# A change to a kernel

A Trainium2 kernel in raw Bass. Each change is traced through the code before it is run; then its result is given, and at the end why.

## The inputs

From the reference program:

~~~python
D_MODEL = 2048
BATCH = 1
SEQ = 256
DEPTH = 1
DEC_BATCH = 8
DEC_SEQ = 8
PAST_LEN = 2048
PAGE_SIZE = 128
D_MIX = 2 * D_MODEL
D_SSM = D_MIX // 2
D_CONV = D_MIX - D_SSM
SSD_HEAD_DIM = 64
SSD_HEADS = D_SSM // SSD_HEAD_DIM
SSD_GROUPS = 4
SSD_REP = SSD_HEADS // SSD_GROUPS
SSD_STATE = 128
SSD_CONV_W = 4
SSD_CHUNK = 128
D_XBC = D_SSM + 2 * SSD_GROUPS * SSD_STATE
CONF_CONV_W = 31
D_FF = 4 * D_MODEL
Z_END = D_SSM
XBC_END = Z_END + D_XBC
DT_END = XBC_END + SSD_HEADS
N_IN = DT_END + 2 * D_CONV
EPS = 1e-6
kernel_name = "hymba_ssd_conformer_sandwich_decoder_step"
_drawn_inputs = setup_inputs
def setup_inputs(seed: int = 0) -> dict:
    key = jax.random.key(seed)
    ks = jax.random.split(key, 24)
    nrm = lambda k, s, sc: jax.random.normal(k, s, jnp.float32) * sc
    dt0 = jnp.exp(jax.random.uniform(ks[8], (DEPTH, SSD_HEADS), jnp.float32) * (math.log(0.1) - math.log(0.001)) + math.log(0.001))
    dt_bias = dt0 + jnp.log(-jnp.expm1(-dt0))
    a_log = jnp.log(jax.random.uniform(ks[9], (DEPTH, SSD_HEADS), jnp.float32, 1.0, 16.0))
    return {
        "x_prompt": nrm(ks[0], (BATCH, SEQ, D_MODEL), 1.0),
        "x_sample": nrm(ks[1], (DEC_BATCH, DEC_SEQ, D_MODEL), 1.0),
        "state_ssm": nrm(ks[2], (DEPTH, DEC_BATCH, SSD_HEADS, SSD_HEAD_DIM, SSD_STATE), 0.3),
        "state_ssd_conv": nrm(ks[3], (DEPTH, DEC_BATCH, SSD_CONV_W - 1, D_XBC), 1.0),
        "state_conformer_conv": nrm(ks[4], (DEPTH, DEC_BATCH, CONF_CONV_W - 1, D_CONV), 0.5),
        "w_in": nrm(ks[5], (DEPTH, D_MODEL, N_IN), D_MODEL ** -0.5),
        "ssd_conv_w": nrm(ks[6], (DEPTH, SSD_CONV_W, D_XBC), SSD_CONV_W ** -0.5),
        "ssd_conv_b": nrm(ks[7], (DEPTH, D_XBC), 0.02),
        "dt_bias": dt_bias,
        "a_log": a_log,
        "d_skip": 1.0 + nrm(ks[10], (DEPTH, SSD_HEADS), 0.1),
        "ssd_norm_w": 1.0 + nrm(ks[11], (DEPTH, D_SSM), 0.05),
        "conf_conv_w": nrm(ks[12], (DEPTH, CONF_CONV_W, D_CONV), CONF_CONV_W ** -0.5),
        "conf_conv_b": nrm(ks[13], (DEPTH, D_CONV), 0.02),
        "conf_norm_w": 1.0 + nrm(ks[14], (DEPTH, D_CONV), 0.05),
        "conf_norm_b": nrm(ks[15], (DEPTH, D_CONV), 0.02),
        "w_out": nrm(ks[16], (DEPTH, D_MIX, D_MODEL), D_MIX ** -0.5),
        "norm_pre_mix": 1.0 + nrm(ks[17], (DEPTH, D_MODEL), 0.05),
        "norm_post_mix": 1.0 + nrm(ks[18], (DEPTH, D_MODEL), 0.05),
        "norm_pre_mlp": 1.0 + nrm(ks[19], (DEPTH, D_MODEL), 0.05),
        "norm_post_mlp": 1.0 + nrm(ks[20], (DEPTH, D_MODEL), 0.05),
        "w_up": nrm(ks[21], (DEPTH, D_MODEL, D_FF), D_MODEL ** -0.5),
        "w_down": nrm(ks[22], (DEPTH, D_FF, D_MODEL), D_FF ** -0.5),
    }
def setup_inputs(seed=0):
    import zlib
    import numpy as np
    out = dict(_drawn_inputs(seed))
    spreads = {}
    factors = {'conf_conv_b': 3.335, 'conf_norm_b': 6.93}
    for name, (base, spread) in spreads.items():
        noise = np.random.default_rng([zlib.crc32(name.encode()), seed]).standard_normal(out[name].shape)
        drawn = base * np.exp(spread * noise) if base else spread * noise
        out[name] = __import__('jax').numpy.asarray(drawn.astype(out[name].dtype))
    for name, factor in factors.items():
        out[name] = (out[name] * factor).astype(out[name].dtype)
    return out
~~~

## The kernel

This version passes the check below. Parts that the changes do not touch are left out, as marked.

~~~python
from contextlib import ExitStack
import numpy as np
import concourse.bass as bass
from concourse import mybir
F32 = mybir.dt.float32
F32R = mybir.dt.float32r
BF16 = mybir.dt.bfloat16
ALU = mybir.AluOpType
ACT = mybir.ActivationFunctionType
ds = bass.ds
P = 128
D = 2048
NT = D // P
SEQ = 256
NB, DS = 8, 8
TOK = SEQ + NB * DS
HEADS, HD, GROUPS, STATE = 32, 64, 4, 128
D_XBC = D + 2 * GROUPS * STATE
NX = D_XBC // P
# ... lines 20 to 24 left out
PEXT = HALO + SEQ
SEXT = HALO + DS
VLEN = PEXT + NB * SEXT
XPEXT = XHALO + SEQ
XSEXT = XHALO + DS
XLEN = XPEXT + NB * XSEXT
VNEW = HALO + NB * DS
# ... lines 32 to 59 left out
def build(nc, x_prompt, x_sample, state_ssm, state_ssd_conv, state_conf, w_in, ssd_conv_w, ssd_conv_b,
# ... lines 61 to 63 left out
    with ExitStack() as ctx:
# ... lines 65 to 87 left out
        xb = place("xb", [P, NX, TOK], at=ar + NT * VLEN)
# ... lines 89 to 109 left out
        h0t = place("h0t", [P, NB, P], at=sc + 2816)
# ... lines 111 to 163 left out
        hts = place("hts", [P, P], at=sm + 3904)
        ysum = place("ysum", [P, TOK], at=sm + 4032)
        gss = place("gss", [P, GROUPS, TOK], at=sm + 4352)
# ... lines 167 to 180 left out
        ps = ctx.enter_context(nc.psum_tensor("ps", [P, 8, 512], F32))
# ... lines 182 to 218 left out
        xtile_trans, xd_ready, seg_done, exp_done, mixw_done = (
            sem("xtile_trans"), sem("xd_ready"), sem("seg_done"), sem("exp_done"),
            sem("mixw_done"))
        h0_in = [sem("h0_in0"), sem("h0_in1")]
        h0_trans, h0t_ready, pstart_done, hts_ready = (
            sem("h0_trans"), sem("h0t_ready"), sem("pstart_done"), sem("hts_ready"))
        selt_ready, cb_masked, span_done = sem("selt_ready"), sem("cb_masked"), sem("span_done")
        ecb_mm, ecb_ready, st_done, hnew_done, pst_done, y_done, y_read, g_done = (
            sem("ecb_mm"), sem("ecb_ready"), sem("st_done"), sem("hnew_done"), sem("pst_done"),
            sem("y_done"), sem("y_read"), sem("g_done"))
# ... lines 229 to 264 left out
        def _(sp):
            sp.dma_start(xn[0:NB * DS, 2, :], x_sample.rearrange("b s d -> (b s) d")).then_inc(x_in[2], 16)
# ... lines 267 to 344 left out
        def _(pool):
# ... lines 346 to 365 left out
            third = seqs(mtri[:, SEQ:TOK])
            v = st.inc(pool.affine_select(out=third, in_=third, compare_op=ALU.is_ge, fill=0.0, base=64,
                                          pattern=[[DS, NB], [1, DS]], channel_multiplier=-1))
            pool.wait_ge(pool_step, v)
            pool.affine_select(out=third, in_=third, compare_op=ALU.is_ge, fill=0.0, base=-64,
                               pattern=[[-DS, NB], [0, DS]], channel_multiplier=1)
# ... lines 372 to 376 left out
            v = st.inc(pool.affine_select(out=blk[:], in_=blk[:], compare_op=ALU.is_ge, fill=0.0, base=-64,
                                          pattern=[[-DS, NB]], channel_multiplier=1))
            pool.wait_ge(pool_step, v)
            pool.affine_select(out=blk[:], in_=blk[:], compare_op=ALU.is_ge, fill=0.0, base=64 + DS - 1,
                               pattern=[[DS, NB]], channel_multiplier=-1).then_inc(consts, 1)
# ... lines 382 to 394 left out
            def gather_v(i):
# ... lines 396 to 399 left out
                pool.tensor_copy(vst[:, :, 0:HALO], v_prompt(2 * i, 2, SEQ, PEXT))
# ... lines 401 to 403 left out
            def store_v(i):
                pool.wait_ge(vtok_ready, i + 1)
                pool.dma_start(p_cc[0, 0, :, ds(256 * i, 256)], vtok[0:HALO, :]).then_inc(vout, 16)
                pool.dma_start(s_cc[0, :, HALO - DS:HALO, ds(256 * i, 256)], vtok[HALO:VNEW, :]
                               ).then_inc(vout, 16)
            def sum_tile(j):
# ... lines 410 to 412 left out
                pool.tensor_tensor(msum[:, 0:SEQ], msum[:, 0:SEQ], vx[:, j, 0:SEQ], ALU.add)
                st.inc(pool.tensor_tensor(seqs(msum[:, SEQ:TOK]), seqs(msum[:, SEQ:TOK]),
                                          v_sample1(j, 0, DS), ALU.add))
# ... lines 416 to 441 left out
            pool.dma_start(s_cc[0, :, 0:HALO - DS, :], state_conf[0, :, DS:HALO, :]).then_inc(old_rows, 16)
# ... lines 443 to 552 left out
        def _(act):
# ... lines 554 to 557 left out
            def split(pair, kq, width=256):
# ... lines 559 to 561 left out
                act.activation(whi[:, kq, :, 0:width], raw[:, kq, :, 0:width], ACT.Copy).then_inc(hi_done, 1)
# ... lines 563 to 567 left out
            for r, c in enumerate((2, 0, 1)):
                n = P if c < 2 else NB * DS
# ... lines 570 to 577 left out
                if r == 0:
                    act.wait_ge(pmx_trans, 1)
                    act.activation(pmx[:], ps[:, 4, 480:480 + NT], ACT.Copy).then_inc(pmx_done, 1)
# ... lines 581 to 585 left out
            def first_halves(h):
                if h == 0:
                    act.wait_ge(raw_ready[0], 16)
                act.activation(whi[:, 0, 2 * h:2 * h + 2, :], raw[:, 0, 2 * h:2 * h + 2, :], ACT.Copy
                               ).then_inc(first_hi if h == 0 else hi_done, 1)
            def x_hi(t):
                act.activation(ahi[:, t, :], ps[:, 4 + t % 4, 0:TOK], ACT.Copy, scale=pmx[:, t:t + 1]
                               ).then_inc(ahi_done, 1)
            def x_keep(t):
                act.activation(xt0[:, t, :], ps[:, 4 + t % 4, 0:TOK], ACT.Copy).then_inc(x_copied, 1)
# ... lines 596 to 615 left out
            def conv_states(batch):
                act.wait_ge(xt_stored, 16)
                act.wait_ge(dt_mm, 1)
                for t in range(2 * batch, 2 * batch + 2):
                    act.wait_ge(cst_trans, t + 1)
                    act.activation(v_sample1(t, 0, HALO), ps[:, 7 - 3 * (t % 2), 0:NB * HALO].rearrange(
                        "p (b j) -> p b j", b=NB), ACT.Copy).then_inc(cst_done, 1)
            def xconv_states(h):
                act.wait_ge(sst_trans, h + 1)
                act.activation(xs[:, 12 * h:12 * h + 12, :], ps[:, 5, 0:288].rearrange("p (t r) -> p t r", t=12),
                               ACT.Copy).then_inc(sst_done, 1)
            def dt_part(c):
# ... lines 628 to 640 left out
                if c == 7:
                    act.wait_ge(dt_trans, 1)
                    act.activation(tcol[:], ps[:, 4, 0:288].rearrange("p (c r) -> p c r", c=3), ACT.Copy
# ... lines 644 to 649 left out
            def v_rows(i):
# ... lines 651 to 653 left out
                act.activation(vtok[:], ps[0:VNEW, 5, 0:256], ACT.Copy).then_inc(vtok_ready, 1)
            def conv_begin(j):
# ... lines 656 to 658 left out
                act.activation(vacc()[:, 0:SEQ], vx[:, j, k:k + SEQ], ACT.Identity, scale=w, bias=b)
                act.activation(seqs(vacc()[:, SEQ:TOK]), v_sample1(j, k, k + DS), ACT.Identity, scale=w,
# ... lines 661 to 686 left out
            act.activation(par[:, :, R_CONV:R_CONV + TAPS].rearrange("p t r -> p r t"),
                           ps[:, 5, 0:TAPS * NT].rearrange("p (r t) -> p r t", t=NT), ACT.Copy)
            act.activation(par[:, :, R_VEC:NROW].rearrange("p t r -> p r t"),
                           ps[:, 6, 0:P].rearrange("p (r t) -> p r t", t=NT), ACT.Copy)
            act.activation(sw[:].rearrange("p t r -> p r t"),
                           ps[:, 6, P:P + (XTAPS + 1) * NX].rearrange("p (r t) -> p r t", t=NX), ACT.Copy
                           ).then_inc(par_done, 1)
            act.wait_ge(dt_mm, 1)
            act.activation(dsum[:], ps[:, 4, 0:TOK], ACT.Copy).then_inc(dt_copied, 1)
# ... lines 696 to 699 left out
            def xbc_evac(i, p):
# ... lines 701 to 706 left out
                act.activation(buf[:, :, :, 0:XHALO],
                               xs[:, ds(4 * i + 2 * p, 2), :].rearrange("p n (b j) -> p n b j", b=NB), ACT.Copy)
                act.activation(xe[:, p, :, XHALO:XPEXT], ps[:, 2 * p:2 * p + 2, 0:SEQ], ACT.Copy)
                act.activation(buf[:, :, :, XHALO:XSEXT],
                               ps[:, 2 * p:2 * p + 2, SEQ:TOK].rearrange("p n (b j) -> p n b j", b=NB),
                               ACT.Copy).then_inc(read_act, 1)
# ... lines 713 to 718 left out
            def xbc_silu(i, p):
                act.wait_ge(xconv_done, 2 * i + p + 1)
                for n in range(2):
                    t = 4 * i + 2 * p + n
                    act.activation(xb[:, t, 0:SEQ], xacc(n)[:, 0:SEQ], ACT.Silu)
                    last = act.activation(seqs(xb[:, t, SEQ:TOK]), seqs(xacc(n)[:, XPEXT:XLEN])[:, :, 0:DS],
                                          ACT.Silu)
                last.then_inc(xb_done, 1)
            def x_rows(i):
# ... lines 728 to 730 left out
                act.activation(xtok[:], ps[0:XNEW, 5, :], ACT.Copy).then_inc(xtok_ready, 1)
# ... lines 732 to 769 left out
            def square_group(gg):
                act.wait_ge(cent_done, gg + 1)
                if gg == 3:
                    act.wait_ge(sq_added, 1)
                buf = sqb[gg if gg < 3 else 1]
                act.activation(buf[:, :, 0:SEQ], v_prompt(4 * gg, 4, 0, SEQ), ACT.Square)
                for n in range(4):
                    last = act.activation(seqs(buf[:, n, SEQ:TOK]), v_sample1(4 * gg + n, 0, DS), ACT.Square)
                last.then_inc(sq_ready, 1)
            z(0)
            with act.Fori(1, 3) as i:
                z(i)
            def conf_silu(gg):
                act.wait_ge(cn_done, gg + 1)
                for t in range(4 * gg, 4 * gg + 4):
                    w, b = par[:, t, R_NW:R_NW + 1], par[:, t, R_NB:R_NB + 1]
                    tile = cf[:, t, :]
                    last = act.activation(tile, tile, ACT.Silu, bias=b, scale=w)
                last.then_inc(silu_done, 1)
            act.wait_ge(vout, 2 * 16 * 8)
            act.wait_ge(xout, 2 * 16 * 6)
            for c in range(8):
                ahead(Q_Z, 3, c)
                if c == 2:
                    square_group(0)
                    square_group(1)
                if c == 3:
                    square_group(2)
                    square_group(3)
                    expect_root()
                if c == 5:
                    act.wait_ge(sq_used, 1)
                    root(rb[:], ps[:, 5, 0:TOK])
                if c == 6:
                    z_silu(3, 0)
            conf_silu(0)
            conf_silu(1)
            z_silu(3, 1)
            conf_silu(2)
            def b_rows(transposed):
                act.activation(bts[64:P, :], transposed, ACT.Copy)
                act.activation(bthi[64:P, :], transposed, ACT.Copy).then_inc(bts_ready, 1)
            def b_masked(i):
                act.wait_ge(bts_ready, i)
                for b in range(NB):
                    last = act.activation(bq[i % 2][64:P, b, :], bts[64:P, :], ACT.Copy, scale=blk[64:P, b:b + 1])
                last.then_inc(bq_ready, 1)
            def b_low(i):
                act.wait_ge(btlo_done, i)
                for b in range(NB):
                    own = slice(64 + 32 * (b // 4), 96 + 32 * (b // 4))
                    last = act.activation(bq[i % 2][32:64, b, :], btlo[own, :], ACT.Copy, scale=blk[own, b:b + 1])
                last.then_inc(bq_ready, 1)
            def b_high(i):
                act.wait_ge(bq_ready, 3 * i - 2)
                for h in range(2):
                    own = slice(64 + 32 * h, 96 + 32 * h)
                    last = act.activation(bq[i % 2][0:32, 4 * h:4 * h + 4, :],
                                          bq[i % 2][own, 4 * h:4 * h + 4, :].bitcast(F32), ACT.Copy)
                last.then_inc(bq_ready, 1)
            def load_h0(T, slot):
                act.dma_start(h0[:, slot], state_ssm[0].rearrange("b (t e) p n -> (e p) t b n", e=2)[:, T]
                              ).then_inc(h0_in[slot], 16)
            def store_h(T):
                act.wait_ge(hnew_done, T + 1)
                act.dma_start(s_ssm[0].rearrange("b (t e) p n -> (e p) t b n", e=2)[:, T], hout[:]
                              ).then_inc(hout_out, 16)
# ... lines 837 to 849 stand in the diff
                act.wait_ge(gn_mm, g + 1)
                act.activation(gss[:, g, :], ps[:, 5, 0:TOK], ACT.Copy).then_inc(gn_kept, 1)
            def gate_root(g):
                act.wait_ge(gn_kept, g + 1)
                act.activation(gss[:, g, :], gss[:, g, :], ACT.Sqrt, bias=eps[:, 0:1], scale=float(GROUPS)
                               ).then_inc(rooted, 1)
            def gate_hi(g):
                act.wait_ge(gn_done, g + 1)
                for t in range(4 * g, 4 * g + 4):
                    act.activation(ghi[:, t, :], zg[:, t, :], ACT.Copy, scale=par[:, t, R_SSD:R_SSD + 1]
                                   ).then_inc(ghi_done, 1)
            def wc(i, final=False):
                for j in range(4):
                    T = 4 * i + j
                    first = isinstance(i, int) and i == 0 and j == 0
                    ahead(Q_WC, i, 2 * j)
                    if not first:
                        ahead(Q_WC, i, 2 * j + 1)
                    if j == 0:
                        act.wait_ge(bt_trans, i + 1)
                        act.activation(btok[:], ps[:, 4, 0:384].rearrange("p (c n) -> p c n", c=3), ACT.Copy
                                       ).then_inc(btok_ready, 1)
                    if first:
# ... lines 873 to 879 stand in the diff
                        for h in range(2):
                            act.activation(xq[h][64:P, :], xdd[64:P, 2, :], ACT.Copy).then_inc(xhi_done, 1)
                    act.wait_ge(h0_trans, T + 1)
                    act.activation(h0t[:, 0:4, :], ps[:, 6, :].rearrange("p (b n) -> p b n", b=4), ACT.Copy)
                    act.activation(h0t[:, 4:8, :], ps[:, 7, :].rearrange("p (b n) -> p b n", b=4), ACT.Copy
                                   ).then_inc(h0t_ready, 1)
                    if i:
                        act.wait_ge(xhi_done, 2 * T - 6)
                        for h in range(2):
                            last = act.activation(xq[h][32:64, :], xdd[64 + 32 * h:96 + 32 * h, 2, :], ACT.Copy)
                        last.then_inc(xq_ready, 1)
                    if not first:
                        act.wait_ge(hnew_done, T)
                    if not (final and j == 3):
                        load_h0(T + 1, (j + 1) % 2)
                    if j == 0 and i >= 2:
                        gate_hi(i - 2)
                    if j == 1 and i >= 1:
# ... lines 898 to 910 stand in the diff
                    if j % 2:
                        p = j // 2
                        act.wait_ge(weights_used, 4 * (Q_WC + 2 * i + p) + 4)
                        act.activation(mix[:, ds(4 * i + 2 * p, 2), :], gemm_bank(0), ACT.Copy
                                       ).then_inc(read_act, 1)
                    if j == 1 and i >= 1:
                        gate_root(i - 1)
                    if j == 2 and i < 3:
                        b_masked(i + 1)
                    if j == 3 and i < 3:
                        b_low(i + 1)
                        b_high(i + 1)
                    store_h(T)
            act.wait_ge(dt_ready, 1)
            act.wait_ge(xb_done, 12)
            act.wait_ge(msum_done, 1)
            load_h0(0, 0)
            act.wait_ge(cn_done, 4)
            for i in range(3):
                wc(i)
            wc(3, final=True)
            ahead(Q_WS, 0, 0)
            gate_hi(2)
            for c in range(1, 4):
                ahead(Q_WS, 0, c)
            gate_keep(3)
            gate_root(3)
            ahead(Q_WS, 0, 4)
            gate_hi(3)
            for c in range(5, 8):
                ahead(Q_WS, 0, c)
            with act.Fori(1, 4) as i:
                for c in range(8):
                    ahead(Q_WS, i, c)
            expect_root()
            ahead(Q_MLP, 0, 0)
            for n in range(2):
                act.wait_ge(mix_last, n + 1)
                act.activation(sqm[:, n, :], mix[:, NT - 2 + n, :], ACT.Square).then_inc(sqm_done, 1)
            act.wait_ge(rms_mm, 1)
            root(q1[:], ps[:, 4, 0:TOK])
            ahead(Q_MLP, 0, 1)
            def square_x1(g):
                act.activation(sqx[:, 4 * g:4 * g + 4, :], mix[:, 4 * g:4 * g + 4, :], ACT.Square
                               ).then_inc(sqx_done, 1)
            for t in range(NT):
                act.wait_ge(xp_done, t + 1)
                act.activation(ahi[:, t, :], mix[:, t, :], ACT.Copy, scale=par[:, t, R_PREMLP:R_PREMLP + 1]
                               ).then_inc(ahi_done, 1)
                if t % 4 == 3:
                    square_x1(t // 4)
                if t in (5, 6, 9, 10):
                    ahead(Q_MLP, 0, {5: 2, 6: 3, 9: 4, 10: 5}[t])
            act.wait_ge(hout_out, 16 * NT)
            act.wait_ge(pst_out, 16 * NT)
            def hidden(q, i, p):
                n = 8 * q + 2 * i + p
                act.wait_ge(rh_done, n + 1)
                act.activation(hs[:], rh[:], ACT.Square).then_inc(hs_done, 1)
                act.wait_ge(hs_done, n + 1)
                act.activation(hhi[:, ds(4 * i + 2 * p, 2), :], hs[:], ACT.Copy).then_inc(hhi_done, 1)
            def up(q, i, c0=0):
                for c in range(c0, 8):
                    ahead(q_up(q), i, c)
                    if c % 4 == 3:
                        hidden(q, i, c // 4)
            def scaled(t):
                act.activation(yw[t // 12][:, t % 12, :], ya[:, t, :], ACT.Copy,
                               scale=par[:, t, R_POSTMLP:R_POSTMLP + 1]).then_inc(yw_done, 1)
            def keep_rows(g):
                act.wait_ge(x1_trans, g + 1)
                act.activation(yo[:, 0:2, 512 * g:512 * g + 512], ps[:, 4:6, :], ACT.Copy)
                rows, col = slice(64 * (g % 2), 64 * (g % 2) + 64), 1024 * (g // 2)
                act.activation(yo[rows, 2, col:col + 512], ps[0:64, 6, :], ACT.Copy).then_inc(x1_rows, 1)
# ... lines 985 to 997 left out
            def down(q, i, last=False):
                for c in range(8):
                    if not (last and c >= 6):
                        ahead(q_down(q), i, c)
                    if c % 4 == 3 and isinstance(q, int) and q == 0:
                        p = c // 4
                        act.wait_ge(weights_used, 4 * (q_down(q) + 2 * i + p) + 4)
                        act.activation(ya[:, ds(4 * i + 2 * p, 2), :], gemm_bank(p), ACT.Copy
# ... lines 1006 to 1037 left out
            for k, (g, c) in enumerate(OUT_BLOCKS):
                if c == 1:
                    act.wait_ge(out_done, k + 1)
                    act.dma_start(y_prompt[0, P:SEQ, 512 * g:512 * g + 512], yo[:, 1, 512 * g:512 * g + 512]
# ... lines 1042 to 1050 left out
        def _(dve):
# ... lines 1052 to 1061 left out
            dve.memset(xn[NB * DS:P, 2, :], 0.0).then_inc(xs_done, 1)
# ... lines 1063 to 1066 left out
            for r, c in enumerate((2, 0, 1)):
                n = P if c < 2 else NB * DS
# ... lines 1069 to 1117 left out
            def dt_part(c):
                if c == 0:
# ... lines 1120 to 1127 left out
                    chain(dve.memset(seqs(hw[:, CUM, SEQ:TOK])[:, :, 0:1], 0.0))
# ... lines 1129 to 1139 left out
                if c == 3:
# ... lines 1141 to 1152 left out
                    dve.tensor_tensor(seqs(hw[:, DL, SEQ:TOK]),
                                      seqs(hw[:, E, SEQ:TOK])[:, :, DS - 1:DS].to_broadcast([HEADS, NB, DS]),
                                      seqs(hw[:, E, SEQ:TOK]), ALU.subtract).then_inc(dt_dve, 1)
# ... lines 1156 to 1174 left out
            def make_v(i):
                dve.wait_ge(weights_used, 8 if isinstance(i, int) and i == 0 else 4 * (Q_GLU + 2 * i + 1) + 4)
                dve.wait_ge(read_act, i + 1)
                dve.tensor_tensor(v_prompt(2 * i, 2, HALO, PEXT), ps[:, 2:4, 0:SEQ], sg[:, :, 0:SEQ], ALU.mult)
                for n in range(2):
                    last = dve.tensor_tensor(v_sample1(2 * i + n, HALO, SEXT), seqs(ps[:, 2 + n, SEQ:TOK]),
                                             seqs(sg[:, n, SEQ:TOK]), ALU.mult)
# ... lines 1182 to 1185 left out
            def conv(j, c):
# ... lines 1187 to 1190 left out
                acc = (vacc()[:, 0:SEQ], seqs(vacc()[:, SEQ:TOK]))
                for k in range(CUTS[c] - 1, CUTS[c + 1] - 1, -1):
                    src = (vx[:, j, k:k + SEQ], v_sample1(j, k, k + DS))
# ... lines 1194 to 1266 left out
            row_p = row[:, 0:SEQ].unsqueeze(1).to_broadcast([P, 4, SEQ])
            row_s = seqs(row[:, SEQ:TOK]).unsqueeze(1).to_broadcast([P, 4, NB, DS])
            def center(gg):
                v = v_prompt(4 * gg, 4, 0, SEQ)
                dve.tensor_tensor(v, v, row_p, ALU.subtract)
                v = v_sample(4 * gg, 4, 0, DS)
                dve.tensor_tensor(v, v, row_s, ALU.subtract).then_inc(cent_done, 1)
            def normalize(gg):
                dve.wait_ge(weights_used, 4 * (Q_WC - 1) + gg + 1)
                out = cf[:, 4 * gg:4 * gg + 4, :]
                dve.tensor_tensor(out[:, :, 0:SEQ], v_prompt(4 * gg, 4, 0, SEQ), row_p, ALU.mult)
                dve.tensor_tensor(out[:, :, SEQ:TOK].rearrange("p n (b j) -> p n b j", b=NB),
                                  v_sample(4 * gg, 4, 0, DS), row_s, ALU.mult).then_inc(cn_done, 1)
# ... lines 1280 to 1300 left out
            ahead(Q_Z, 3, 4)
            dve.wait_ge(rooted, 2)
            dve.reciprocal(row, rb[:]).then_inc(var_root, 1)
            dve.wait_ge(var_root, 1)
            normalize(0)
            normalize(1)
            ahead(Q_Z, 3, 7)
            conf_act(0)
            normalize(2)
            normalize(3)
            conf_act(1)
            xt3 = ps[:, 4, 0:384].rearrange("p (c h d) -> p c h d", c=3, h=2)
            def gate_scale(g):
                dve.wait_ge(rooted, 3 + g)
                dve.reciprocal(gss[:, g, :], gss[:, g, :]).then_inc(gn_root, 1)
            def gate_mult(g):
                dve.wait_ge(gn_root, g + 1)
                dve.tensor_tensor(zg[:, 4 * g:4 * g + 4, :], zg[:, 4 * g:4 * g + 4, :],
                                  gss[:, g, :].unsqueeze(1).to_broadcast([P, 4, TOK]), ALU.mult
                                  ).then_inc(gn_done, 1)
            def gate_lo(g):
                for t in range(4 * g, 4 * g + 4):
                    dve.wait_ge(ghi_done, t + 1)
                    dve.scalar_tensor_tensor(out=glo[:, t, :], in0=zg[:, t, :], scalar=par[:, t, R_SSD:R_SSD + 1],
                                             in1=ghi[:, t, :].bitcast(F32), op0=ALU.mult, op1=ALU.subtract
                                             ).then_inc(gact_ready, 1)
            def b_lowest(i):
                dve.wait_ge(bts_ready, i)
                dve.tensor_tensor(btlo[64:P, :], bts[64:P, :], bthi[64:P, :].bitcast(F32), ALU.subtract
                                  ).then_inc(btlo_done, 1)
            def wc(i):
                for j in range(4):
                    T = 4 * i + j
                    first = isinstance(i, int) and i == 0 and j == 0
                    if not first:
                        ahead(Q_WC, i, 2 * j)
                    dve.wait_ge(xtile_trans, T + 1)
                    if not first:
                        dve.wait_ge(y_done, T)
                    dve.tensor_tensor(xd[:].rearrange("p c (h d) -> p c h d", h=2), xt3,
                                      tcol[:, :, ds(HEADS + 2 * T, 2)].unsqueeze(3).to_broadcast([P, 3, 2, HD]),
                                      ALU.mult)
                    dve.tensor_tensor(xdd[:].rearrange("p c (h d) -> p c h d", h=2), xt3,
                                      tcol[:, :, ds(2 * HEADS + 2 * T, 2)].unsqueeze(3).to_broadcast([P, 3, 2, HD]),
                                      ALU.mult).then_inc(xd_ready, 1)
                    cb = ps[:, 2, 0:TOK]
                    if j == 0:
                        dve.wait_ge(cb_done, i + 1)
                        dve.tensor_tensor(cb, cb, mtri[:], ALU.mult).then_inc(cb_masked, 1)
                        dve.wait_ge(cb_masked, i + 1)
                    if first:
                        conf_act(2)
                    dve.wait_ge(exp_done, 2 * T + 1)
                    dve.tensor_tensor(wgt[:, 0, :], cb, wgt[:, 0, :], ALU.mult).then_inc(mixw_done, 1)
                    if i:
                        dve.wait_ge(xhi_done, 2 * T - 6)
                        for h in range(2):
                            own = slice(64 + 32 * h, 96 + 32 * h)
                            last = dve.tensor_tensor(xq[h][0:32, :], xdd[own, 2, :], xq[h][own, :].bitcast(F32),
                                                     ALU.subtract)
                        last.then_inc(xq_ready, 1)
                    if j == 2 and i < 3:
                        b_lowest(i + 1)
                    if first:
                        dve.wait_ge(btok_ready, i + 1)
                        dve.tensor_tensor(bm[:], btok[:, 2, :].unsqueeze(1).to_broadcast([P, NB, P]),
                                          blk[:].unsqueeze(2).to_broadcast([P, NB, P]), ALU.mult
# ... lines 1368 to 1373 stand in the diff
                    dve.wait_ge(exp_done, 2 * T + 2)
                    dve.tensor_tensor(wgt[:, 1, :], cb, wgt[:, 1, :], ALU.mult).then_inc(mixw_done, 1)
# ... lines 1376 to 1383 stand in the diff
                        dve.wait_ge(hout_out, 16 * T)
                        dve.wait_ge(pst_out, 16 * T)
                    v = st.inc(dve.tensor_scalar(s0s[:], ps[:, 4, 0:P], ecb[:, P - 1:P], None, ALU.mult))
                    dve.wait_ge(dve_step, v)
                    dve.tensor_tensor(pst[:], ps[:, 4, P:2 * P], s0s[:], ALU.add).then_inc(pst_done, 1)
                    for b in range(NB):
                        col = P + DS * b + DS - 1
                        last = dve.scalar_tensor_tensor(
                            out=hout[:, b, :], in0=h0[:, j % 2, b, :], scalar=ecb[:, col:col + 1],
                            in1=ps[:, 6 + b // 4, (b % 4) * P:(b % 4 + 1) * P], op0=ALU.mult, op1=ALU.add)
                    last.then_inc(hnew_done, 1)
                    dve.wait_ge(y_done, T + 1)
                    v1 = st.inc(dve.tensor_tensor(yoff[:], ps[:, 5, TOK:512], ecb[:], ALU.mult))
                    v2 = st.inc(dve.scalar_tensor_tensor(
                        out=ysum[:], in0=xb[:, T, :], scalar=par[:, T, R_DSKIP:R_DSKIP + 1],
                        in1=ps[:, 5, 0:TOK], op0=ALU.mult, op1=ALU.add))
                    dve.wait_ge(dve_step, v2)
                    dve.tensor_tensor(ysum[:, P:TOK], ysum[:, P:TOK], yoff[:], ALU.add).then_inc(y_read, 1)
                    dve.wait_ge(y_read, T + 1)
                    dve.tensor_tensor(zg[:, T, :], ysum[:], zg[:, T, :], ALU.mult).then_inc(g_done, 1)
                    dve.wait_ge(g_done, T + 1)
            dve.wait_ge(dt_ready, 1)
            dve.wait_ge(read_act, 28)
            for i in range(4):
                wc(i)
            def first_ws():
                ahead(Q_WS, 0, 0)
                gate_lo(2)
                for c in range(1, 4):
                    ahead(Q_WS, 0, c)
                gate_scale(3)
                gate_mult(3)
                ahead(Q_WS, 0, 4)
                gate_lo(3)
                for c in range(5, 8):
                    ahead(Q_WS, 0, c)
                dve.wait_ge(hout_out, 16 * NT)
                for c in range(3):
                    last = dve.tensor_scalar(diag[:, c, :], ident[:], sx[:, c:c + 1], None, ALU.mult)
                last.then_inc(sdiag_done, 1)
                for p in range(2):
                    dve.wait_ge(weights_used, 4 * Q_WS + 7 + p)
                    m = mix[:, 2 * p:2 * p + 2, :]
                    dve.tensor_tensor(m, gemm_bank(p), m, ALU.add).then_inc(read_dve, 1)
            def scale_x(g):
                x = xr[:, 4 * g:4 * g + 4, :]
                dve.tensor_tensor(x, x, ps[:, 5, 0:TOK].unsqueeze(1).to_broadcast([P, 4, TOK]), ALU.mult
                                  ).then_inc(q1s_done, 1)
            def ws(i, last=False, scale_from=None):
                for c in range(8):
                    ahead(Q_WS, i, c)
                    if scale_from is not None and c in (1, 5):
                        scale_x(scale_from + c // 4)
                    if c % 4 == 3:
                        p = c // 4
                        if not (last and p):
                            dve.wait_ge(weights_used, 4 * (Q_WS + 2 * i + p) + 4)
                        if last and p:
                            for n in range(2):
                                dve.wait_ge(*((mix_tile, 1) if n == 0 else (weights_used, 4 * (Q_WS + 7) + 4)))
                                m = mix[:, NT - 2 + n, :]
                                ins = dve.tensor_tensor(m, ps[:, 2 + n, 0:TOK], m, ALU.add)
                                ins.then_inc(mix_last, 1)
                            dve.sem_inc(read_dve, 1)
                        else:
                            m = mix[:, ds(4 * i + 2 * p, 2), :]
                            dve.tensor_tensor(m, gemm_bank(p), m, ALU.add).then_inc(read_dve, 1)
# ... lines 1451 to 1586 left out
        def _(pe):
# ... lines 1588 to 1667 left out
            for k in range(NT):
                own = slice(HEADS * (k % 4), HEADS * (k % 4) + HEADS)
# ... lines 1670 to 1781 left out
            def scan_front(i, j):
                T = 4 * i + j
                first = isinstance(i, int) and i == 0 and j == 0
                if j == 0:
                    if not first:
                        pe.wait_ge(pst_done, T)
                        pe.wait_ge(hts_ready, T)
# ... lines 1789 to 1792 left out
                    for c, off in enumerate((0, P, TOK - P)):
                        last = pe.transpose(ps[:, 4, c * P:(c + 1) * P], xb[:, NT + i, off:off + P], ident[:])
                    last.then_inc(bt_trans, 1)
                    for c, off in enumerate((0, P, TOK - P)):
                        hi = min((c + 1) * P, TOK)
                        last = pe.matmul(ps[:, 2, c * P:hi], xb[:, NT + i, off:off + P], xb[:, NT + GROUPS + i, c * P:hi],
                                         start=True, stop=True)
                    last.then_inc(cb_done, 1)
                    pe.wait_ge(btok_ready, i + 1)
                else:
                    pe.wait_ge(pst_done, T)
                for c, off in enumerate((0, P, TOK - P)):
                    last = pe.transpose(ps[:, 4, c * P:(c + 1) * P], xb[:, T, off:off + P], ident[:])
                last.then_inc(xtile_trans, 1)
                if j == 2 and i < 3:
                    pe.wait_ge(bts_ready, i + 1)
                segment(T, 0, first)
                pe.wait_ge(h0_in[j % 2], 16 * (2 * i + j // 2 + 1))
                if not first:
                    pe.wait_ge(hnew_done, T)
                for b in range(NB):
                    last = pe.transpose(ps[:, 6 + b // 4, (b % 4) * P:(b % 4 + 1) * P], h0[:, j % 2, b, :],
                                        ident[:])
                last.then_inc(h0_trans, 1)
                if j == 1 and i:
                    gate_mean(i - 1)
            def gate_mean(g):
                pe.wait_ge(gss_done, g + 1)
                pe.wait_ge(y_read, 4 * g + 5 if g < 3 else NT)
                pe.matmul(ps[:, 5, 0:TOK], mean1[:], gss[:, g, :], start=True, stop=True).then_inc(gn_mm, 1)
            def segment(T, e, first):
                if not (first and e == 0):
                    pe.wait_ge(exp_done, 2 * T + e)
                pe.matmul(ps[:, 3, 0:TOK], sel[:, ds(2 * T + e, 1)].to_broadcast([P, P]), cum3[:],
                          start=True, stop=True).then_inc(seg_done, 1)
            def within():
                for c in range(3):
                    lo, hi = c * P, min((c + 1) * P, TOK)
                    for e in range(2):
                        last = pe.matmul(ps[e * HD:(e + 1) * HD, 5, lo:hi], xd[:, c, e * HD:(e + 1) * HD],
                                         wgt[:, e, lo:hi], start=True, stop=True)
                return last
            def scan_back(i, j):
                T = 4 * i + j
                first = isinstance(i, int) and i == 0 and j == 0
                if j == 1 and i < 3:
                    pe.wait_ge(exp_done, 2 * T + 1)
                    pe.transpose(ps[:, 3, TOK:448], xb[:, NT + i + 1, TOK - P:TOK], ident[:]).then_inc(bts_trans, 1)
                segment(T, 1, first)
                if not first:
                    pe.wait_ge(ecb_ready, T)
                pe.wait_ge(selt_ready, T + 1)
                pe.wait_ge(mixw_done, 2 * T + 1)
                pe.matmul(ps[:, 2, TOK:512], selt[:].rearrange("p h d -> p (h d)"),
                          ecum3[:, P:TOK], start=True, stop=True).then_inc(ecb_mm, 1)
                pe.wait_ge(xd_ready, T + 1)
                pe.wait_ge(btok_ready, i + 1)
                pe.matmul(ps[:, 4, 384:512], btok[:, 0, :], xdd[:, 0, :], start=True, stop=True
                          ).then_inc(pstart_done, 1)
                if not first:
                    pe.wait_ge(y_read, T)
                if j == 1 and i:
                    pe.wait_ge(gn_kept, i)
                pe.wait_ge(h0t_ready, T + 1)
                if i == 0:
                    pe.wait_ge(bm_ready, 1)
                    for h in range(2):
                        own_rows = slice(64 + 32 * h, 96 + 32 * h)
                        pe.matmul(ps[:, 6 + h, :], xdd[own_rows, 2, :], bm[own_rows, 4 * h:4 * h + 4, :],
                                  start=True, stop=True)
                else:
                    pe.wait_ge(xq_ready, 2 * T - 6)
# ... lines 1865 to 1880 stand in the diff
                first = isinstance(i, int) and i == 0
                for j in range(4):
                    p, kq = j // 2, 2 * (j % 2)
                    if first and j < 2:
                        pe.wait_ge(act_ready, NT + 4 * kq + 4)
                    if kq == 0:
                        pe.wait_ge(read_act, 28 + 2 * i + p if not first or p else 27)
                    granule(Q_WC + 2 * i + p, kq, 0, ahi, alo)
                    scan_front(i, j)
                    if first and j < 2:
                        pe.wait_ge(act_ready, NT + 4 * kq + 8)
                    granule(Q_WC + 2 * i + p, kq + 1, 0, ahi, alo)
                    scan_back(i, j)
            for i in range(4):
                wc(i)
            def piece(s, slot, kq, bank, hi, lo, first=False):
                pe.wait_ge(lo_done[slot], s // 4 + 1)
                for n in range(2):
                    out = ps[:, bank + n, 0:TOK]
                    for k in range(4):
                        kk = 4 * kq + k
                        if first and n == 0:
                            pe.wait_ge(act_ready, 2 * NT + kk + 1)
                        wh, wl = whi[:, slot, k, n * P:(n + 1) * P], wlo[:, slot, k, n * P:(n + 1) * P]
                        pe.matmul(out, wh, hi[:, kk, :], start=(kk == 0), stop=False)
                        pe.matmul(out, wh, lo[:, kk, :], start=False, stop=False)
                        last = pe.matmul(out, wl, hi[:, kk, :], start=False, stop=(kk == NT - 1))
                last.then_inc(weights_used, 1)
            def gemm(pair0, i, hi, lo, counts, operand=None):
                for p in range(2):
                    for s, v in counts(p):
                        pe.wait_ge(s, v)
                    for kq in range(4):
                        if operand and p == 0:
                            pe.wait_ge(operand[0], operand[1] + operand[2] * (kq + 1))
                        granule(pair0 + 2 * i + p, kq, 2 * p, hi, lo)
            for s in range(8):
                p, kq = WS_FIRST[s]
                if s == 0:
                    pe.wait_ge(read_act, 36)
                if s == 2:
                    pe.wait_ge(mixw_done, 2 * NT)
                    pe.wait_ge(ecb_ready, NT)
                if s == 3:
                    gate_mean(3)
                pe.wait_ge(gact_ready, 4 * kq + 4)
                piece(4 * Q_WS + s, s % 4, kq, 2 * p, ghi, glo)
            pe.wait_ge(sdiag_done, 1)
            pe.wait_ge(rooted, 6)
            for c in range(3):
                last = pe.matmul(ps[:, 5, c * P:min((c + 1) * P, TOK)], ones[:], diag[:, c, 0:min(P, TOK - c * P)],
                                 start=True, stop=True)
            last.then_inc(s_mm, 1)
            with pe.Fori(1, 3) as i:
                gemm(Q_WS, i, ghi, glo, lambda p: [(read_dve, 8 + 2 * i + p - 1)])
            for p in range(2):
                pe.wait_ge(read_dve, 8 + 6 + p - 1)
                for kq in range(4):
                    granule(Q_WS + 6 + p, kq, 2 * p, ghi, glo, by_tile=mix_tile if p and kq == 3 else None)
            pe.wait_ge(acc_done, 1)
            pe.matmul(ps[:, 4, 0:TOK], mean1[:], acc2[:, 0, :], start=True, stop=False)
            for n in range(2):
                pe.wait_ge(sqm_done, n + 1)
                last = pe.matmul(ps[:, 4, 0:TOK], mean1[:], sqm[:, n, :], start=False, stop=(n == 1))
            last.then_inc(rms_mm, 1)
            pe.wait_ge(hnew_done, NT)
            wide = ghi[:].rearrange("p t n -> p (t n)")[:, 0:512]
# ... lines 1948 to 1986 left out
            def quarter(q, last_read):
# ... lines 1988 to 1994 left out
            def turn_x1(g):
# ... lines 1996 to 1998 left out
                for n in range(4):
                    t, cols = 4 * g + n, slice(n * P, (n + 1) * P)
                    pe.transpose(ps[:, 4, cols], mix[:, t, 0:P], ident[:])
                    pe.transpose(ps[:, 5, cols], mix[:, t, P:SEQ], ident[:])
                    last = pe.transpose(ps[0:64, 6, cols], mix[:, t, SEQ:TOK], ident[:])
                last.then_inc(x1_trans, 1)
            quarter(1, lambda p: [(read_act, 43 + p)])
            quarter(2, lambda p: [(read_dve, 15 + p)])
            quarter(3, lambda p: [(read_dve, 23 + p)])
# ... lines 2008 to 2026 left out
            def mean_rows(squares, first, stop):
# ... lines 2028 to 2030 left out
                for h in range(2):
                    last = pe.matmul(ps[64 * h:64 * h + 64, COL_BANKS[2], 0:1], squares[:, SEQ:TOK], mean1[:, 0:1],
                                     start=first, stop=stop)
                return last
            def turn_out(k):
# ... lines 2036 to 2038 left out
                for h in range(2 if c == 2 else 1):
                    for n in range(4):
                        t = 4 * (g + h) + n
                        rows, lo = (slice(0, P), c * P) if c < 2 else (slice(64 * h, 64 * h + 64), SEQ)
# ... lines 2043 to 2068 left out
_OUTS = [(1, SEQ, D), (NB, DS, D), (1, 1, HEADS, HD, STATE), (1, 1, XHALO, D_XBC), (1, 1, HALO, D),
# ... lines 2070 to 2085 left out
~~~

## The check

Each version is built for the chip and then run in the instruction-level simulator with its race detector on. The run must end, and the outputs must be finite and agree with the reference within bounds. A version can fail by a data race, a semaphore race, a deadlock, NaN or inf, wrong values, a read of memory that it has not written, or a refusal by the build. The simulator fills memory that was never written with NaN and refuses most reads of bytes that still belong to an earlier tile.

## Change 1, to the kernel above

~~~diff
--- before.py
+++ after.py
@@ -837,13 +837,14 @@
                 act.wait_ge(pst_done, T + 1)
                 act.dma_start(p_ssm[0, 0].rearrange("(t e) p n -> (e p) t n", e=2)[:, T], pst[:]
                               ).then_inc(pst_out, 16)
-            def decay(T, e):
+            def distances(T, e):
                 act.wait_ge(seg_done, 2 * T + e + 1)
                 for c in range(3):
                     lo, hi = c * P, min((c + 1) * P, TOK)
                     last = act.activation(wgt[:, e, lo:hi], ps[:, 3, lo:hi], ACT.Relu, scale=-1.0,
                                           bias=tcol[:, c, ds(2 * T + e, 1)])
                 last.then_inc(span_done, 1)
+            def decays(T, e):
                 act.wait_ge(span_done, 2 * T + e + 1)
                 act.activation(wgt[:, e, :], wgt[:, e, :], ACT.Exp, scale=-1.0).then_inc(exp_done, 1)
             def gate_keep(g):
@@ -873,7 +874,8 @@
                         conf_silu(3)
                     else:
                         act.wait_ge(y_done, T)
-                    decay(T, 0)
+                    distances(T, 0)
+                    decays(T, 0)
                     if i:
                         act.wait_ge(xd_ready, T + 1)
                         act.wait_ge(st_done, T)
@@ -898,13 +900,14 @@
                         gate_keep(i - 1)
                     if first:
                         ahead(Q_WC, i, 2 * j + 1)
+                    distances(T, 1)
+                    act.wait_ge(pstart_done, T + 1)
+                    act.activation(hts[:], ps[:, 4, 384:512], ACT.Copy).then_inc(hts_ready, 1)
+                    decays(T, 1)
                     act.wait_ge(ecb_mm, T + 1)
                     if not first:
                         act.wait_ge(y_read, T)
                     act.activation(ecb[:], ps[:, 2, TOK:512], ACT.Copy).then_inc(ecb_ready, 1)
-                    act.wait_ge(pstart_done, T + 1)
-                    act.activation(hts[:], ps[:, 4, 384:512], ACT.Copy).then_inc(hts_ready, 1)
-                    decay(T, 1)
                     if j == 1 and i < 3:
                         act.wait_ge(bts_trans, i + 1)
                         b_rows(ps[64:P, 3, TOK:448])
@@ -1368,6 +1371,8 @@
                                           ).then_inc(bm_ready, 1)
                     if j == 1 and i >= 2:
                         gate_lo(i - 2)
+                    if j == 2 and i >= 1:
+                        gate_scale(i - 1)
                     if j == 3 and i >= 1:
                         gate_mult(i - 1)
                     ahead(Q_WC, i, 0 if first else 2 * j + 1)
@@ -1376,8 +1381,6 @@
                     if first:
                         conf_act(3)
                         ahead(Q_WC, i, 1)
-                    if j == 2 and i >= 1:
-                        gate_scale(i - 1)
                     dve.wait_ge(st_done, T + 1)
                     dve.wait_ge(ecb_ready, T + 1)
                     if not first:
@@ -1865,16 +1868,16 @@
                     pe.wait_ge(bq_ready, 3 * i)
                     for h in range(2):
                         pe.matmul(ps[:, 6 + h, :], xq[h][:], bq[i % 2][:, 4 * h:4 * h + 4, :], start=True, stop=True)
+                for b in range(NB):
+                    for e in range(4):
+                        quarter = slice(e * P // 4, (e + 1) * P // 4)
+                        pe.matmul(ps[quarter, 5, 448 + DS * b:456 + DS * b], h0t[:, b, quarter],
+                                  xb[:, NT + GROUPS + i, SEQ + DS * b:SEQ + DS * (b + 1)], start=True, stop=True)
                 pe.wait_ge(hts_ready, T + 1)
                 pe.matmul(ps[:, 5, TOK:448], hts[:], xb[:, NT + GROUPS + i, P:SEQ], start=True, stop=True)
                 for c in range(2):
                     last = pe.matmul(ps[:, 4, c * P:(c + 1) * P], xdd[:, c, :], btok[:, c, :], start=True, stop=True)
                 last.then_inc(st_done, 1)
-                for b in range(NB):
-                    for e in range(4):
-                        quarter = slice(e * P // 4, (e + 1) * P // 4)
-                        pe.matmul(ps[quarter, 5, 448 + DS * b:456 + DS * b], h0t[:, b, quarter],
-                                  xb[:, NT + GROUPS + i, SEQ + DS * b:SEQ + DS * (b + 1)], start=True, stop=True)
                 pe.wait_ge(mixw_done, 2 * T + 2)
                 within().then_inc(y_done, 1)
             def wc(i):
~~~

### Trace

1. The hunks, in order.
   - ACT `decay` is split into `distances` (bank 3 to `wgt[:, e]`, `span_done`) and `decays` (Exp in place, `exp_done`).
   - The e=0 call is the same pair back to back.
   - For e=1 the order becomes `distances`, `hts` copy (bank 4, 384:512), `decays`, then the `ecb` copy (bank 2, 320:512).
   - DVE `gate_scale(i - 1)` moves ahead of `ahead` and the second weight product.
   - PE's 32 `h0t` matmuls into bank 5, 448:512, move ahead of the `hts_ready` wait.

2. The split counts. For T=0, `distances(0, 0)` raises `span_done` to 1 and `decays(0, 0)` waits for 1. `distances(0, 1)` raises it to 2, and `decays(0, 1)` waits for 2. At T=31 the e=1 value is 64. ACT alone increments it in the printed code, so Exp follows the Relu writes.

3. Can `distances(T, 1)` overwrite `wgt[:, 1]` too early? For T>0 ACT has already passed `act.wait_ge(y_done, T)`, and `y_done` rises after `within()` of T-1. The earlier DVE product was ordered by `mixw_done` before that matmul. At T=0 no scan tile has used it. The slot is free.

4. Bank 3. `segment(T, 1)` waits `exp_done` 2T+1, raised by `decays(T, 0)`. The next `segment(T+1, 0)` waits 2T+2, raised after the new Relu reads. At j=1 the B transpose goes into columns 320:448 before `segment(T, 1)`. `b_rows` reads it later, and PE at j=2 waits `bts_ready` i+1 before its next segment. The bank stays ordered.

5. Is there a cycle through `pstart_done`? ACT now waits for it before `exp_done` 2T+2. PE reaches that matmul after `exp_done` 2T+1, `ecb_ready` T, `selt_ready` T+1, `mixw_done` 2T+1, `xd_ready` T+1 and `btok_ready`. None needs the second Exp or this tile's `ecb` copy. At T=0, `ecb_ready` is skipped; at T=5, `ecb_ready` 5 came from T=4. The producer of `selt_ready` is left out. The later `ecb_mm` wait is already satisfied on PE's path to `pstart_done`. No cycle shows.

6. Bank 2 gives the sharpest question: `exp_done` 2T+2 used to follow the `ecb` copy and no longer does. PE's `ecb_mm` write precedes `pstart_done` in program order, and the Trainium skill says matmuls start and complete in order. ACT waits `pstart_done` before Exp, so DVE's `cb` read, waiting for 2T+2, follows the PE write.

7. ACT's read of `ps[:, 2, TOK:512]` and DVE's read of `cb` can now overlap. They are reads of disjoint columns with no data hazard. The Trainium skill's PSUM page nevertheless says ACT and DVE reads on one bank and quadrant collide on silicon. Whether this check models a collision of two reads is not settled by the printed code. This remains the open risk, and it recurs for every T.

8. Later writers of bank 2. The next `ecb` matmul waits `ecb_ready` T+1. At j=0 the new `cb` matmul waits `pst_done`, which follows DVE's `ecb_ready` wait. WS piece s=2 waits `ecb_ready` NT and `mixw_done` 2*NT. Both reads are covered. The SBUF `ecb` overwrite still waits `y_read` T.

9. `hts` and bank 4. ACT reads after `pstart_done` T+1; DVE's `xt3` reads ended before `xd_ready` T+1, which PE awaited. The state matmuls into bank 4 follow `hts_ready`. The previous `hts` read precedes this `pstart_done` in PE order.

10. Moved PE matmuls. `h0t_ready` T+1 precedes them. `y_read` T clears the bank 5 reads, and `gn_kept` i clears ACT's bank 5 read into `gss` at j=1. The groups use `start=True, stop=True` with disjoint outputs, so cleared written bits lose no accumulation. DVE reads bank 5 only after `y_done`, later in PE order. At T=0 the last printed ACT bank 5 read precedes `h0t_ready` in ACT's queue.

11. `gate_scale`. At i=1, j=2, it waits `rooted` 3; `gate_root(0)` ran in ACT's j=1 before `store_h(5)`. It needs nothing from DVE's j=2. `gate_mult` at j=3 waits `gn_root` 1. For i=3 the values are 5 and 3. Bytes and counts agree.

12. No write race or cycle appears. The riskiest new access is DVE's bank 2 `cb` product: `pstart_done` before `decays` orders it behind PE's write, while its overlap with ACT's read is the residual doubt. The forecast is a pass, held down by that bank overlap.

Verdict before the run: it passes the check (chance of passing: 66 in 100).

### Result

The version failed with a data race.

~~~text
PsumBankConflict: PSUM bank conflict (core 0): DVE READ(ps) and the earlier Activation READ(ps) both use PSUM bank 2, partitions 0-31, and nothing orders them: the earlier instruction is Activation instruction #442 and engine DVE is only synchronized with Activation instructions through #441.
Prior Instruction I-2451 : ACT Activation wait:S[ecb_mm]>=1 out=[dt.float32@ecb_132_set:[[192, 128], [1, 192]]] in=[dt.float32@ps_set+1344:[[4096, 128], [1, 192]], 0, 1, 0] func=ActivationFunctionType.Copy  update:S[ecb_ready]++1
Current Instruction I-7082 : DVE TensorTensor wait:S[exp_done]>=2 out=[dt.float32@wgt_129_set+320:[[640, 128], [1, 320]]] in=[dt.float32@ps_set+1024:[[4096, 128], [1, 320]], dt.float32@wgt_129_set+320:[[640, 128], [1, 320]]] op=AluOpType.mult  update:S[mixw_done]++1
~~~

## Trying a fix

Step 7 found this: ACT's I-2451 reads bank 2 for `ecb`, DVE's I-7082 reads `cb` there. `exp_done` 2 covers Activation #441, the Exp, not #442. DVE needs `ecb_ready` T+1 before its second weight product; waiting there keeps ACT's new order.

~~~diff
--- before.py
+++ after.py
@@ -1378,4 +1378,5 @@
                     ahead(Q_WC, i, 0 if first else 2 * j + 1)
                     dve.wait_ge(exp_done, 2 * T + 2)
+                    dve.wait_ge(ecb_ready, T + 1)
                     dve.tensor_tensor(wgt[:, 1, :], cb, wgt[:, 1, :], ALU.mult).then_inc(mixw_done, 1)
                     if first:
~~~

`ecb_ready` T+1 is raised by the very copy that was unordered, so the two bank 2 reads can no longer overlap at any T. The copy needs `ecb_mm` T+1 and `y_read` T, and PE's path to them needs only `mixw_done` 2T+1, so no cycle closes. The next tile's product follows the copy through `exp_done`. A second conflict at a later T, or in left-out code, is the remaining risk, and a small one. Chance of passing: 88 in 100.

The patched version passed the check.

The run confirms the forecast of a pass; the patched version was not run on a chip. The patch cures the fault and gives up the second weight product's freedom to run before or beside the `ecb` copy; the later `ecb_ready` T+1 wait becomes redundant. "PE's path to them needs only `mixw_done` 2T+1" is false: `ecb_mm` also follows PE's waits for `exp_done`, `selt_ready` and, after T=0, `ecb_ready` T, and DVE raises `y_read`. The producer of `selt_ready` is left out, so that no cycle closes rests on the run as well as on the printed lines.

## Why change 1 failed

The deciding rule is on the Trainium skill's PSUM page: accesses by any two of TensorE, ScalarE and VectorE to one bank and quadrant at the same time collide, reads against reads and disjoint columns included. Before the change, `decay(T, 1)` stood after the `ecb` copy on ACT's queue, so DVE's wait for the second Exp covered the copy too.

A chip would be exposed as well: the page records an error status and mostly wrong data for colliding readers when they overlap in time.

The trace in hindsight. Step 7 found the exact pair and then let it go: "Whether this check models a collision of two reads is not settled by the printed code." The check fails a version for a data race, and the page that step 7 itself cites includes reads against reads. The printed lines give the two reads no order, whatever the timing: the only `ecb_ready` T+1 wait on DVE's printed path came after the product. The body of DVE's `ahead` is left out; the message confirms that nothing there orders them.

Step 7 also wrote "no data hazard", although the page says colliding readers mostly get wrong data. Step 12 therefore weighed an unordered access as mere doubt. Step 8's "Both reads are covered" holds against later PE writers, not between the two readers. Step 6 is right that PE's write into bank 2 is ordered before DVE's read, but that does not order ACT's read.

Step 2's "At T=31" is wrong: `T = 4 * i + j` with i and j below 4 ends at 15, where the e=1 value of `span_done` is 32. The slip does not bear on the failure.

To carry over. When a semaphore increment moves ahead of a PSUM access on the same engine, check every engine whose order rests on it for any access to that bank and quadrant, reads and disjoint columns included; each such access needs some other order against the one left behind.
